# A change to a kernel

A Trainium2 kernel in Tile. Each change is traced through the code before it is run; then its result is given, and at the end why.

## The inputs

From the reference program:

~~~python
D_MODEL = 1024
BATCH = 1
SEQ = 256
DEPTH = 2
N_MIXERS = 2
N_RET_LAYERS = (DEPTH + 1) // 2
N_MLA_LAYERS = DEPTH // 2
MIX_WIDTH = D_MODEL
MEM_LEN = 256
MEM_HEADS = 4
MEM_HEAD_DIM = 64
MEM_WIDTH = MEM_HEADS * MEM_HEAD_DIM
TOK_WIDTH = MIX_WIDTH - MEM_WIDTH
RET_HEADS = 6
RET_DK = 128
RET_DV = TOK_WIDTH // RET_HEADS
RET_CHUNK = 128
RET_IN = 4 * TOK_WIDTH + MEM_WIDTH
MLA_HEADS = 6
MLA_NOPE = 64
MLA_ROPE = 32
MLA_DV = TOK_WIDTH // MLA_HEADS
MLA_Q_RANK = 256
MLA_KV_RANK = 128
MLA_IN = MLA_Q_RANK + MLA_KV_RANK + MLA_ROPE + MEM_WIDTH
MLA_SCALE = (MLA_NOPE + MLA_ROPE) ** -0.5
Q_BLOCK = 128
D_FF = 2816
FFN_RES_WEIGHT = 0.5
ROPE_THETA = 10000.0
NORM_EPS = 1e-6
kernel_name = "hybrid_retention_mla_memory_macaron_encoder"
_drawn_inputs = setup_inputs
def setup_inputs(seed: int = 0) -> dict:
    key = jax.random.key(seed)
    ks = jax.random.split(key, 17)
    f32 = jnp.float32
    def w(k, shape, fan_in):
        return jax.random.normal(k, shape, f32) * (fan_in ** -0.5)
    def gain(k, shape):
        return 1.0 + 0.02 * jax.random.normal(k, shape, f32)
    x = jax.random.normal(ks[0], (BATCH, SEQ, D_MODEL), f32)
    mem = jax.random.normal(ks[1], (BATCH, MEM_LEN, D_MODEL), f32)
    offsets = jax.random.randint(ks[2], (BATCH, 1), 0, 1024, dtype=jnp.int32)
    positions = (offsets + jnp.arange(SEQ, dtype=jnp.int32)[None, :]).astype(jnp.int32)
    base_decay = jnp.log(1.0 - 2.0 ** (-5.0 - jnp.arange(RET_HEADS, dtype=f32)))
    ret_log_decay = base_decay[None, None, :] * (1.0 + 0.05 * jax.random.normal(ks[10], (N_RET_LAYERS, 2, RET_HEADS), f32))
    return {
        "x": x,
        "mem": mem,
        "positions": positions,
        "norm_gains": gain(ks[3], (DEPTH, 6, D_MODEL)),
        "ffn_w_gu": w(ks[4], (DEPTH, 2, D_MODEL, 2 * D_FF), D_MODEL),
        "ffn_w_down": w(ks[5], (DEPTH, 2, D_FF, D_MODEL), D_FF),
        "w_o": w(ks[6], (DEPTH, MIX_WIDTH, D_MODEL), MIX_WIDTH),
        "mem_norm": gain(ks[7], (D_MODEL,)),
        "mem_w_kv": w(ks[8], (DEPTH, D_MODEL, 2 * MEM_WIDTH), D_MODEL),
        "ret_w_in": w(ks[9], (N_RET_LAYERS, D_MODEL, RET_IN), D_MODEL),
        "ret_log_decay": ret_log_decay,
        "ret_head_norm": gain(ks[11], (N_RET_LAYERS, RET_HEADS, RET_DV)),
        "mla_w_in": w(ks[12], (N_MLA_LAYERS, D_MODEL, MLA_IN), D_MODEL),
        "mla_q_norm": gain(ks[13], (N_MLA_LAYERS, MLA_Q_RANK)),
        "mla_kv_norm": gain(ks[14], (N_MLA_LAYERS, MLA_KV_RANK)),
        "mla_w_uq": w(ks[15], (N_MLA_LAYERS, MLA_Q_RANK, MLA_HEADS * (MLA_NOPE + MLA_ROPE)), MLA_Q_RANK),
        "mla_w_ukv": w(ks[16], (N_MLA_LAYERS, MLA_KV_RANK, MLA_HEADS * (MLA_NOPE + MLA_DV)), MLA_KV_RANK),
    }
def setup_inputs(seed=0):
    import zlib
    import numpy as np
    out = dict(_drawn_inputs(seed))
    spreads = {}
    factors = {'mem_norm': 7.669, 'ret_head_norm': 9.759, 'mla_q_norm': 5.77, 'mla_kv_norm': 3.926}
    for name, (base, spread) in spreads.items():
        noise = np.random.default_rng([zlib.crc32(name.encode()), seed]).standard_normal(out[name].shape)
        drawn = base * np.exp(spread * noise) if base else spread * noise
        out[name] = __import__('jax').numpy.asarray(drawn.astype(out[name].dtype))
    for name, factor in factors.items():
        out[name] = (out[name] * factor).astype(out[name].dtype)
    return out
~~~

## The kernel

This version passes the check below. Parts that the changes do not touch are left out, as marked.

~~~python
import math
from contextlib import ExitStack
import concourse.bass as bass
import concourse.tile as tile
from concourse import mybir
from concourse.masks import make_identity
from concourse._compat import with_exitstack
F32 = mybir.dt.float32
BF16 = mybir.dt.bfloat16
F32R = mybir.dt.float32r
I32 = mybir.dt.int32
AF = mybir.ActivationFunctionType
ALU = mybir.AluOpType
AX = mybir.AxisListType
P = 128
DM = 1024
KB = DM // P
FF = 2816
FC = 256
NFC = FF // FC
EPS = 1e-6
RH = 6
MH = 4
TWO_PI = 2.0 * math.pi
@with_exitstack
def kernel_body(ctx, tc, x, mem, positions, norm_gains, ffn_w_gu, ffn_w_down, w_o,
                        mem_norm, mem_w_kv, ret_w_in, ret_log_decay, ret_head_norm,
                        mla_w_in, mla_q_norm, mla_kv_norm, mla_w_uq, mla_w_ukv, inv_freq, out):
    nc = tc.nc
    V, S, G, T = nc.vector, nc.scalar, nc.gpsimd, nc.tensor
    const = ctx.enter_context(tc.tile_pool(name="const", bufs=1))
    wp = ctx.enter_context(tc.tile_pool(name="wp", bufs=9))
    zp = ctx.enter_context(tc.tile_pool(name="zp", bufs=4))
    wk = ctx.enter_context(tc.tile_pool(name="wk", bufs=2))
    sm = ctx.enter_context(tc.tile_pool(name="sm", bufs=3))
    ps = ctx.enter_context(tc.tile_pool(name="ps", bufs=8, space=bass.MemoryType.PSUM))
    ctx.enter_context(tc.manual_schedule(engines={mybir.EngineType.PE}))
    def t2(name, n=512, dt=F32):
        return wk.tile([P, n], dt, name=name, tag="t2", bufs=7)
    def k1(name, n=256, dt=F32):
        return wk.tile([P, n], dt, name=name, tag="k1", bufs=13)
    def esm(name):
        return wk.tile([P, 512], F32, name=name, tag="e", bufs=5)
    def bank():
        return ps.tile([P, 512], F32, name="bank", tag="bank")
    def raw_tile():
        return wp.tile([P, 1024], F32, name="raw", tag="raw", bufs=5)
    def bcast(dst, src):
        nc.scalar.dma_start(out=dst, in_=src.partition_broadcast(P))
    def gain_tile(src, tag):
        g = wk.tile([P, DM], F32, name=tag, tag=tag, bufs=1)
        bcast(g, src)
        return g
    def split(src, hi, lo):
        S.copy(out=hi, in_=src)
        V.tensor_tensor(out=lo, in0=src, in1=hi.bitcast(F32), op=ALU.subtract)
    def weights(src, cols):
        raw = raw_tile()
        dst = raw[:, :cols]
        if len(src.shape) == 3:
            dst = dst.rearrange("p (k n) -> p k n", k=src.shape[1])
        if len(src.shape) == 4:
            dst = dst.rearrange("p (k h n) -> p k h n", k=src.shape[1], h=src.shape[2])
            for k in range(src.shape[1]):
                nc.sync.dma_start(out=dst[:, k], in_=src[:, k])
        else:
            nc.sync.dma_start(out=dst, in_=src)
        wh = wp.tile([P, 1024], F32R, name="wh", tag="wh")
        wl = wp.tile([P, 1024], F32R, name="wl", tag="wl")
        split(raw[:, :cols], wh[:, :cols], wl[:, :cols])
        return wh, wl
    def mm3(dst, ah, al, bh, bl, start, stop):
        T.matmul(out=dst, lhsT=ah, rhs=bh, start=start, stop=False)
        T.matmul(out=dst, lhsT=ah, rhs=bl, start=False, stop=False)
        T.matmul(out=dst, lhsT=al, rhs=bh, start=False, stop=stop)
    def rsqrt(dst, src):
        G.tensor_tensor(out=dst, in0=src, in1=nhalf.broadcast_to(list(src.shape)), op=ALU.pow)
    def rstd_of(halves, scale, eps, tag):
        ss = sm.tile([P, 2], F32, name="ss", tag="ss")
        for i, h in enumerate(halves):
            junk = wk.tile([P, 512], BF16, name="junk", tag="junk", bufs=1)
            S.activation(out=junk[:, :h.shape[1]], in_=h, func=AF.Square, scale=scale,
                         accum_out=ss[:, i:i + 1])
        ms = sm.tile([P, 1], F32, name="ms", tag="ms")
        if len(halves) == 2:
            V.scalar_tensor_tensor(out=ms, in0=ss[:, 0:1], scalar=eps, in1=ss[:, 1:2],
                                   op0=ALU.add, op1=ALU.add)
        else:
            V.tensor_scalar(out=ms, in0=ss[:, 0:1], scalar1=eps, scalar2=None, op0=ALU.add)
        r = sm.tile([P, 1], F32, name=tag, tag=tag)
        rsqrt(r, ms)
        return r
    def transposes(srcs):
        tp = bank()
        for j, s in enumerate(srcs):
            T.transpose(out=tp[:s.shape[1], j * P:(j + 1) * P], in_=s, identity=ident)
        return tp
    def transposed(srcs, dsth, dstl):
        v = transposes(srcs)[:, :len(srcs) * P]
        split(v, dsth, dstl)
    def ztile():
        zh = zp.tile([P, KB * P], F32R, name="zh", tag="zh")
        zl = zp.tile([P, KB * P], F32R, name="zl", tag="zl")
        return zh, zl
    class Z:
        pass
    def halves(a):
        return [a[:, 0:512], a[:, 512:1024]]
    def pre(t, gain):
        z = Z()
        parts = []
        for i in range(2):
            p = t2("z")
            V.tensor_tensor(out=p, in0=halves(xt[t])[i], in1=halves(gain)[i], op=ALU.mult)
            parts.append(p)
        z.r = rstd_of(halves(xt[t]), 1.0 / 32.0, EPS, "rstd")
        def put():
            z.h, z.l = ztile()
            for i in range(2):
                transposed([parts[i][:, j * P:(j + 1) * P] for j in range(4)], halves(z.h)[i], halves(z.l)[i])
        z.put = put
        return z
    def post(t, accs, gain, half, next_gain):
        ys = []
        for i in range(2):
            y = t2("y")
            V.tensor_tensor(out=y, in0=accs[i], in1=halves(gain)[i], op=ALU.mult)
            ys.append(y)
        r = rstd_of(accs, 1.0 / 16.0 if half else 1.0 / 32.0, (4.0 if half else 1.0) * EPS, "prs")
        for i in range(2):
            xx = halves(xt[t])[i]
            V.scalar_tensor_tensor(out=xx, in0=ys[i], scalar=r, in1=xx, op0=ALU.mult, op1=ALU.add)
            if next_gain is None:
                nc.sync.dma_start(out=out[0, t * P:(t + 1) * P, i * 512:(i + 1) * 512], in_=xx)
        return None if next_gain is None else pre(t, next_gain)
    def ffn(l, j, zs, gains, extra=()):
        wgu, wd = ffn_w_gu[l, j], ffn_w_down[l, j]
        gu_w, d_w, act, at = {}, {}, {}, {}
        accs = [[None, None], [None, None]]
        extra = dict(extra)
        def load_gu(c):
            gu_w[c] = [weights(wgu[2 * u * P:(2 * u + 2) * P, :]
                               .rearrange("(k p) (h f) -> p k h f", p=P, h=2)[:, :, :, c * FC:(c + 1) * FC],
                               1024) for u in range(KB // 2)]
        def load_d(c):
            d_w[c] = [weights(wd[c * FC + b * P:c * FC + (b + 1) * P, :], 1024) for b in range(2)]
        def gu(t, c, part=None):
            z = zs[t]
            if c not in gu_w:
                load_gu(c)
            if part != 1:
                act[t, c] = bank()
            p = act[t, c]
            for k in range(KB) if part is None else range(part * 4, part * 4 + 4):
                wh, wl = gu_w[c][k // 2]
                n = slice((k % 2) * 512, (k % 2 + 1) * 512)
                m = slice(k * P, (k + 1) * P)
                mm3(p, z.h[:, m], z.l[:, m], wh[:, n], wl[:, n], k == 0, k == KB - 1)
            if part == 0:
                return
            s = k1("s")
            S.activation(out=s, in_=p[:, 0:FC], func=AF.Silu, scale=z.r)
            a = k1("a")
            V.scalar_tensor_tensor(out=a, in0=p[:, FC:2 * FC], scalar=z.r, in1=s,
                                   op0=ALU.mult, op1=ALU.mult)
            act[t, c] = a
        def tr(t, c):
            a = act.pop((t, c))
            ah, al = k1("ah", FC, F32R), k1("al", FC, F32R)
            transposed([a[:, 0:P], a[:, P:2 * P]], ah, al)
            at[t, c] = ah, al
        def down(t, c, hs=(0, 1)):
            if c not in d_w:
                load_d(c)
            ah, al = at[t, c]
            for i in hs:
                if c == 0:
                    accs[t][i] = bank()
                for b in range(2):
                    wh, wl = d_w[c][b]
                    n = slice(i * 512, (i + 1) * 512)
                    m = slice(b * P, (b + 1) * P)
                    mm3(accs[t][i], ah[:, m], al[:, m], wh[:, n], wl[:, n],
                        c == 0 and b == 0, c == NFC - 1 and b == 1)
        C = NFC - 1
        gu(0, 0)
        gu(0, 1)
        tr(0, 0)
        zs[1].put()
        gu(1, 0)
        down(0, 0)
        tr(0, 1)
        gu(1, 1)
        tr(1, 0)
        down(0, 1)
        gu(0, 2)
        down(1, 0)
        tr(1, 1)
        tr(0, 2)
        gu(1, 2)
        down(1, 1)
        down(0, 2)
        tr(1, 2)
        for c in range(3, C):
            gu(0, c)
            down(1, c - 1)
            tr(0, c)
            gu(1, c)
            if c == 4:
                gain_post, next_gain = gains()
            if c in extra:
                extra[c]()
            if c < C - 1:
                down(0, c)
                tr(1, c)
        gu(0, C)
        down(0, C - 1)
        tr(1, C - 1)
        tr(0, C)
        gu(1, C, 0)
        down(0, C)
        z0 = post(0, accs[0], gain_post, True, next_gain)
        gu(1, C, 1)
        down(1, C - 1, (0,))
        tr(1, C)
        down(1, C - 1, (1,))
# ... lines 227 to 229 left out
    class OutProj:
        def __init__(self, l, cs, order):
            self.l, self.cs, self.order, self.w = l, cs, order, {}
            self.accs = [None, None]
            self.done = [0, 0]
        def __call__(self, t, n=1, last=False):
            blks = self.order[self.done[t]:self.done[t] + n]
            for k in blks:
# ... lines 238 to 241 left out
            ch, cl = self.cs[t]
            its = [(k, i) for i in range(2) for k in blks] if last else [(k, i) for k in blks for i in range(2)]
            for k, i in its:
                wh, wl = self.w[k]
                m = slice(k * P, (k + 1) * P)
                c = slice(i * 512, (i + 1) * 512)
                mm3(self.accs[t][i], ch[:, m], cl[:, m], wh[:, c], wl[:, c],
                    k == self.order[0], k == self.order[-1])
            self.done[t] += len(blks)
    class Mem:
        def __init__(self, l):
            self.l = l
        def load(self, mt):
            if mt == 0:
                self.gain = raw_tile()
                bcast(self.gain, mem_norm)
                self.T = [ztile(), ztile()]
            parts = []
            for i in range(2):
                m_ = t2("m")
                nc.scalar.dma_start(out=m_, in_=mem[0, mt * P:(mt + 1) * P, i * 512:(i + 1) * 512])
                parts.append(m_)
            r = rstd_of(parts, 1.0 / 32.0, EPS, "rstd")
            for i in range(2):
                V.scalar_tensor_tensor(out=parts[i], in0=parts[i], scalar=r, in1=halves(self.gain)[i],
                                       op0=ALU.mult, op1=ALU.mult)
            self.parts = parts
        def put(self, mt):
            for i in range(2):
                tp = transposes([self.parts[i][:, j * P:(j + 1) * P] for j in range(4)])
                sub = lambda a: a.rearrange("p (j m) -> p j m", j=4)[:, :, mt * P:(mt + 1) * P]
                split(tp.rearrange("p (j m) -> p j m", j=4), sub(self.T[i][0]), sub(self.T[i][1]))
        def keys(self):
            self.w = [weights(mem_w_kv[self.l, 2 * u * P:(2 * u + 2) * P, :]
                              .rearrange("(k p) n -> p k n", p=P), 1024) for u in range(4)]
            self.mkT = wk.tile([P, 2, 256], F32, name="mkT", tag="mkT", bufs=1)
            p = bank()
            for b in range(2):
                for k in range(KB):
                    wh, wl = self.w[k // 2]
                    n = slice((k % 2) * 512 + b * P, (k % 2) * 512 + (b + 1) * P)
                    m = slice((k % 4) * 256, (k % 4 + 1) * 256)
                    th, tl = self.T[k // 4]
# ... lines 285 to 287 left out
        def values(self):
            self.mv = wk.tile([P, 2, 256], F32, name="mv", tag="mvv", bufs=1)
            p = bank()
            for mt in range(2):
                for k in range(KB):
                    wh, wl = self.w[k // 2]
                    n = slice((k % 2) * 512 + 256, (k % 2) * 512 + 512)
                    m = slice((k % 4) * 256 + mt * P, (k % 4) * 256 + (mt + 1) * P)
                    th, tl = self.T[k // 4]
                    mm3(p[:, mt * 256:(mt + 1) * 256], th[:, m], tl[:, m], wh[:, n], wl[:, n],
                        k == 0, k == KB - 1)
            S.copy(out=self.mv.rearrange("p b m -> p (b m)"), in_=p)
    def put_T(o, cs, blk):
        for t in range(2):
            m = slice(blk * P, (blk + 1) * P)
            split(o[:, t * P:(t + 1) * P], cs[t][0][:, m], cs[t][1][:, m])
    class Head:
        def __init__(self, scale, q, k, v, rows, done):
            self.scale, self.q, self.k, self.v, self.rows, self.done = scale, q, k, v, rows, done
        def scores(self):
            sc = bank()
            for t in range(2):
                T.matmul(out=sc[:, t * 256:(t + 1) * 256], lhsT=self.q(t), rhs=self.k(), start=True, stop=True)
            v = sc.rearrange("p (n m) -> p n m", n=2)
            nb = sm.tile([P, 2], F32, name="nb", tag="nb")
            V.tensor_reduce(out=nb, in_=v, axis=AX.X, op=ALU.max)
            V.tensor_scalar(out=nb, in0=nb, scalar1=-self.scale, scalar2=None, op0=ALU.mult)
            e = self.e = esm("e")
            su = sm.tile([P, 2], F32, name="su", tag="su")
            for i in range(2):
                S.activation(out=e[:, i * 256:(i + 1) * 256], in_=v[:, i, :], func=AF.Exp, scale=self.scale,
                             bias=nb[:, i:i + 1], accum_out=su[:, i:i + 1])
            rs = sm.tile([P, 2], F32, name="rs", tag="rs")
            V.reciprocal(out=rs, in_=su)
            for i in range(2):
                V.tensor_scalar(out=e[:, i * 256:(i + 1) * 256], in0=e[:, i * 256:(i + 1) * 256],
                                scalar1=rs[:, i:i + 1], scalar2=None, op0=ALU.mult)
        def trans(self):
            tp = transposes([self.e[:, (t * 2 + m) * P:(t * 2 + m + 1) * P] for m in range(2) for t in range(2)])
            self.pT = esm("pT")
            S.copy(out=self.pT, in_=tp)
        def values(self):
            o, rows = self.done[0](), self.rows
            for m in range(2):
                T.matmul(out=o[rows, 0:256], lhsT=self.v(m), rhs=self.pT[:, m * 256:(m + 1) * 256],
                         start=m == 0, stop=m == 1)
            self.done[1](o)
    def mem_heads(mem_kv, qmT, cs):
        res = []
        for pr in range(2):
            hold = []
            def get(hold=hold):
                if not hold:
                    hold.append(bank())
                return hold[0]
            for hh in range(2):
                rows = slice(hh * 64, (hh + 1) * 64)
                res.append(Head(
                    64 ** -0.5,
                    lambda t, rows=rows, pr=pr: qmT[rows, pr, t * P:(t + 1) * P],
                    lambda rows=rows, pr=pr: mem_kv.mkT[rows, pr, :],
                    lambda m, c=(2 * pr + hh) * 64: mem_kv.mv[:, m, c:c + 64],
                    rows,
                    (get, (lambda o, pr=pr: put_T(o, cs, 6 + pr)) if hh else (lambda o: None))))
        return res
    def qm_tile():
        return wk.tile([P, 2, 256], F32, name="qmT", tag="qmT", bufs=1)
    def qm_put(qm, t, qmT):
        tp = transposes([qm[:, 0:P], qm[:, P:2 * P]])
        S.copy(out=qmT[:, :, t * P:(t + 1) * P], in_=tp[:, 0:256].rearrange("p (b q) -> p b q", b=2))
    def project(z, units, width, c0=0):
        p = bank()
        for k in range(KB):
            wh, wl, off = units[k]
            m = slice(k * P, (k + 1) * P)
            n = slice(off + c0, off + c0 + width)
            mm3(p[:, :width], z.h[:, m], z.l[:, m], wh[:, n], wl[:, n], k == 0, k == KB - 1)
        return p
    def rope_tables(n, src, name):
        invb = k1("invb", n)
        bcast(invb, src)
        c1 = 6.28125
        c2 = TWO_PI - c1
        c2 -= c2 % 2 ** -21
        c3 = TWO_PI - c1 - c2
        tabs = []
        for t in range(2):
            ang = k1("ang", n)
            V.tensor_scalar(out=ang, in0=invb, scalar1=posf[:, t:t + 1], scalar2=None, op0=ALU.mult)
            tab = const.tile([P, 2, 2 * n], F32, name=f"{name}{t}")
            for which in range(2):
                kk = k1("kk", n)
                V.tensor_scalar(out=kk, in0=ang, scalar1=1.0 / TWO_PI,
                                scalar2=0.25 if which == 0 else 0.0, op0=ALU.mult, op1=ALU.add)
                V.tensor_scalar(out=kk, in0=kk, scalar1=12582912.0, scalar2=None, op0=ALU.add)
                V.tensor_scalar(out=kk, in0=kk, scalar1=-12582912.0, scalar2=None, op0=ALU.add)
                rr = k1("rr", n)
                prev = ang
                for cst in (c1, c2, c3):
                    V.scalar_tensor_tensor(out=rr, in0=kk, scalar=-cst, in1=prev, op0=ALU.mult, op1=ALU.add)
                    prev = rr
                if which == 0:
                    V.tensor_scalar(out=rr, in0=rr, scalar1=math.pi / 2, scalar2=None, op0=ALU.add)
                lim = 3.1415925
                V.tensor_scalar(out=rr, in0=rr, scalar1=lim, scalar2=-lim, op0=ALU.min, op1=ALU.max)
                if which == 0:
                    S.activation(out=tab[:, 0, 0:n], in_=rr, func=AF.Sin)
                    V.tensor_copy(out=tab[:, 0, n:2 * n], in_=tab[:, 0, 0:n])
                else:
                    S.activation(out=tab[:, 1, n:2 * n], in_=rr, func=AF.Sin)
                    V.tensor_scalar(out=tab[:, 1, 0:n], in0=tab[:, 1, n:2 * n], scalar1=-1.0, scalar2=None,
                                    op0=ALU.mult)
            tabs.append(tab)
        return tabs
    def rope(src, dst, heads, half, tab, tmp):
        c = tab[:, 0, :].unsqueeze(1).broadcast_to([P, heads, 2 * half])
        s0 = tab[:, 1, 0:half].unsqueeze(1).broadcast_to([P, heads, half])
        s1 = tab[:, 1, half:2 * half].unsqueeze(1).broadcast_to([P, heads, half])
        V.tensor_tensor(out=tmp[:, :, 0:half], in0=src[:, :, half:2 * half], in1=s0, op=ALU.mult)
        V.tensor_tensor(out=tmp[:, :, half:2 * half], in0=src[:, :, 0:half], in1=s1, op=ALU.mult)
        V.tensor_tensor(out=dst, in0=src, in1=c, op=ALU.mult)
        V.tensor_tensor(out=dst, in0=dst, in1=tmp, op=ALU.add)
    def heads_view(a, h):
        return a.rearrange("p (h d) -> p h d", h=h)
    def retention(zs, mkv, gains):
        w = ret_w_in[0]
        units = {}
        def load(key):
            if key in units:
                return units[key]
            kind, g = key
            res = []
            for u in range(4):
                rows = w[2 * u * P:(2 * u + 2) * P, :]
                if kind == "qm":
                    wh, wl = weights(rows[:, 3072:3328].rearrange("(k p) n -> p k n", p=P), 512)
                    width = 256
                else:
                    base = 0 if kind == "qk" else 1536
                    wh, wl = weights(rows[:, base:base + 1536].rearrange("(k p) (h f) -> p k h f", p=P, h=2)
                                     [:, :, :, g * 256:(g + 1) * 256], 1024)
                    width = 512
                res += [(wh, wl, 0), (wh, wl, width)]
            units[key] = res
            return res
        vs, gs, qkT, qr_, pTs, ypair, yns = {}, {}, {}, {}, {}, {}, {}
        cs = [None, None]
        def qk(g, t):
            p = project(zs[t], load(("qk", g)), 512)
            q = t2("qk")
            S.activation(out=q, in_=p, func=AF.Copy, scale=zs[t].r)
            qr, tmp = t2("qr"), t2("tmp")
            rope(heads_view(q, 4), heads_view(qr, 4), 4, 64, rtab[t], heads_view(tmp, 4))
            qr_[g, t] = qr
        def qk_put(g, t):
            if t == 0:
                qkT[g] = wk.tile([P, 4, 256], F32, name="qkT", tag="A", bufs=2)
            tp = transposes([qr_[g, t][:, j * P:(j + 1) * P] for j in range(4)])
            S.copy(out=qkT[g][:, :, t * P:(t + 1) * P], in_=heads_view(tp, 4))
        def vg(g, t):
            r = zs[t].r
            p = project(zs[t], load(("vg", g)), 512)
            v = k1("v")
            S.activation(out=v, in_=p[:, 0:256], func=AF.Copy, scale=r)
            vs[g, t] = v
            nr = sm.tile([P, 1], F32, name="nr", tag="nr")
            V.tensor_scalar(out=nr, in0=r, scalar1=-1.0, scalar2=None, op0=ALU.mult)
            ex = k1("ex")
            S.activation(out=ex, in_=p[:, 256:512], func=AF.Exp, scale=nr)
            gg = k1("g")
            V.scalar_tensor_tensor(out=gg, in0=p[:, 256:512], scalar=r, in1=hnorm[:, g * 256:(g + 1) * 256],
                                   op0=ALU.mult, op1=ALU.mult)
            V.tensor_scalar(out=ex, in0=ex, scalar1=1.0, scalar2=None, op0=ALU.add)
            V.reciprocal(out=ex, in_=ex)
            V.tensor_tensor(out=gg, in0=gg, in1=ex, op=ALU.mult)
            gs[g, t] = gg
        def scores(g):
            for hh in range(2):
                h = 2 * g + hh
                dec = wk.tile([P, 512], F32, name="dec", tag="dec", bufs=2)
                V.tensor_scalar(out=dec, in0=dB, scalar1=lgb[:, RH + h:RH + h + 1], scalar2=None, op0=ALU.mult)
                V.scalar_tensor_tensor(out=dec, in0=dA, scalar=lgb[:, h:h + 1], in1=dec,
                                       op0=ALU.mult, op1=ALU.add)
                S.activation(out=dec, in_=dec, func=AF.Exp)
                sc = bank()
                for s in range(2):
                    T.matmul(out=sc[:, s * 256:(s + 1) * 256], lhsT=qkT[g][:, 2 + hh, s * P:(s + 1) * P],
                             rhs=qkT[g][:, hh, :], start=True, stop=True)
                pT = esm("pTr")
                V.scalar_tensor_tensor(out=pT, in0=sc, scalar=P ** -0.5, in1=dec, op0=ALU.mult, op1=ALU.mult)
                pTs[g, hh] = pT
        def values(g):
            yp = bank()
            for hh in range(2):
                for t in range(2):
                    for s in range(2):
                        T.matmul(out=yp[:, t * 256 + hh * P:t * 256 + (hh + 1) * P],
                                 lhsT=pTs[g, hh][:, s * 256 + t * P:s * 256 + (t + 1) * P],
                                 rhs=vs[g, s][:, hh * P:(hh + 1) * P], start=s == 0, stop=s == 1)
            for t in range(2):
                mv_ = sm.tile([P, 2, 2], F32, name="mv", tag="mv")
                for hh in range(2):
                    st = sm.tile([P, 6], F32, name="st", tag="st")
                    V.bn_stats(out=st, in_=yp[:, t * 256 + hh * P:t * 256 + (hh + 1) * P])
                    V.bn_aggr(out=mv_[:, hh, :], in_=st)
                ve = sm.tile([P, 2], F32, name="ve", tag="ve")
                V.tensor_scalar(out=ve, in0=mv_[:, :, 1], scalar1=EPS, scalar2=None, op0=ALU.add)
                rs = sm.tile([P, 2], F32, name="lrs", tag="lrs")
                rsqrt(rs, ve)
                yn = k1("yn")
                for hh in range(2):
                    V.tensor_scalar(out=yn[:, hh * P:(hh + 1) * P],
                                    in0=yp[:, t * 256 + hh * P:t * 256 + (hh + 1) * P],
                                    scalar1=mv_[:, hh, 0:1], scalar2=rs[:, hh:hh + 1],
                                    op0=ALU.subtract, op1=ALU.mult)
                V.tensor_tensor(out=yn, in0=yn, in1=gs[g, t], op=ALU.mult)
                yns[g, t] = yn
        def y_put(g, t):
            sl = slice(g * 256, (g + 1) * 256)
            yn = yns[g, t]
            transposed([yn[:, 0:P], yn[:, P:2 * P]], cs[t][0][:, sl], cs[t][1][:, sl])
        qms = {}
        def qm(t):
            p = project(zs[t], load(("qm", 0)), 256)
            qms[t] = k1("qm")
            S.activation(out=qms[t], in_=p[:, 0:256], func=AF.Copy, scale=zs[t].r)
        mkv.keys()
        zs[0].put()
        mkv.values()
        qm(0)
        qk(0, 0)
        zs[1].put()
        qmT = qm_tile()
        qm_put(qms[0], 0, qmT)
        qm(1)
# ... lines 523 to 525 left out
        M = mem_heads(mkv, qmT, cs)
        hnorm = raw_tile()[:, 0:RH * P]
        bcast(hnorm, ret_head_norm[0].rearrange("h d -> (h d)"))
        qk_put(0, 0)
        vg(0, 0)
        dd = raw_tile()
        di = t2("di", 512, I32)
        G.iota(out=di, pattern=[[-P, 2], [1, 256]], base=0, channel_multiplier=-1)
        dA, dB = dd[:, 0:512], dd[:, 512:1024]
        V.tensor_copy(out=dA, in_=di)
        V.tensor_scalar(out=dB, in0=dA, scalar1=-1.0, scalar2=0.0, op0=ALU.mult, op1=ALU.max)
        V.tensor_scalar(out=dA, in0=dA, scalar1=0.0, scalar2=None, op0=ALU.max)
        M[0].scores()
        qk_put(0, 1)
        vg(0, 1)
        M[1].scores()
        scores(0)
# ... lines 543 to 547 left out
        qk_put(1, 0)
        vg(1, 0)
        M[0].values()
        M[1].values()
        M[2].scores()
        qk_put(1, 1)
        y_put(0, 0)
        y_put(0, 1)
        vg(1, 1)
        M[3].scores()
        scores(1)
        gain_post, next_gain = gains()
        qk(2, 0)
        M[2].trans()
# ... lines 562 to 564 left out
        qk_put(2, 0)
        vg(2, 0)
        M[2].values()
        M[3].values()
        qk_put(2, 1)
        y_put(1, 0)
        y_put(1, 1)
        vg(2, 1)
        scores(2)
        W = OutProj(0, cs, [0, 1, 6, 7, 2, 3, 4, 5])
        W(0, 4)
# ... lines 576 to 579 left out
        W(1, 1)
        W(0, 2, True)
        z0 = post(0, W.accs[0], gain_post, False, next_gain)
        y_put(2, 1)
        W(1, 2)
        W(1, 2, True)
        z1 = post(1, W.accs[1], gain_post, False, next_gain)
        return [z0, z1]
    def mla(zs, mkv, gains):
        NQ = 416
        SC = 96 ** -0.5
        gc = wk.tile([P, 384], F32, name="gc", tag="dec", bufs=2)
        bcast(gc[:, 0:256], mla_q_norm[0])
        bcast(gc[:, 256:384], mla_kv_norm[0])
        qT = wk.tile([P, RH, 256], F32, name="mqT", tag="A", bufs=2)
        kT = wk.tile([P, RH, 256], F32, name="mkTT", tag="A", bufs=2)
# ... lines 596 to 599 left out
        def lat(t):
# ... lines 601 to 612 left out
            kr = krs[t] = wk.tile([P, 32], F32, name="kr", tag="kr", bufs=2)
            krt = wk.tile([P, 96], F32, name="krt", tag="krt", bufs=2)
            rope(heads_view(la[:, 384:416], 1), heads_view(kr, 1), 1, 16, mtab[t], heads_view(krt[:, 0:32], 1))
            lats[t] = cn
        def lat_put(t):
            cTs[t] = [k1("cT", 256, F32R) for _ in range(4)]
            cn = lats[t]
            transposed([cn[:, j * P:(j + 1) * P] for j in range(2)], cTs[t][0], cTs[t][1])
            transposed([cn[:, 256:384]], cTs[t][2][:, 0:P], cTs[t][3][:, 0:P])
        def qm(t):
            p = project(zs[t], units, 256, NQ)
            qms[t] = k1("qm")
            S.activation(out=qms[t], in_=p[:, 0:256], func=AF.Copy, scale=zs[t].r)
        def up_q(t, i):
# ... lines 627 to 634 left out
            qs = qs_[t, i] = wk.tile([P, 3, 96], F32, name="qs", tag="s2", bufs=2)
            S.copy(out=qs, in_=heads_view(p[:, :288], 3))
            tmp = wk.tile([P, 96], F32, name="krt", tag="krt", bufs=2)
            rope(qs[:, :, 64:96], qs[:, :, 64:96], 3, 16, mtab[t], heads_view(tmp, 3))
        def q_put(t, i):
            tp = transposes([qs_[t, i][:, j, :] for j in range(3)])
            S.copy(out=qT[0:96, 3 * i:3 * i + 3, t * P:(t + 1) * P], in_=heads_view(tp[0:96, 0:384], 3))
        def up_kv(t, i):
# ... lines 643 to 653 left out
            ks = ks_[t, i] = wk.tile([P, 2, 96], F32, name="ks", tag="s2", bufs=2)
# ... lines 655 to 658 left out
        def k_put(t, i):
            tp = transposes([ks_[t, i][:, j, :] for j in range(2)])
            S.copy(out=kT[0:96, 2 * i:2 * i + 2, t * P:(t + 1) * P], in_=heads_view(tp[0:96, 0:256], 2))
# ... lines 662 to 676 left out
        M = mem_heads(mkv, qmT, cs)
# ... lines 678 to 706 left out
        def head(h):
            return Head(SC, lambda t: qT[0:96, h, t * P:(t + 1) * P], lambda: kT[0:96, h, :],
                        lambda m: vv[m, h // 2][:, (h % 2) * P:(h % 2 + 1) * P], slice(0, P),
                        (bank, lambda o: put_T(o, cs, h)))
        H = M + [head(h) for h in range(RH)]
        W = OutProj(1, cs, [6, 7, 0, 1, 2, 3, 4, 5])
# ... lines 713 to 725 left out
        W(1, 1)
        W(0, 2, True)
        z0 = post(0, W.accs[0], gain_post, False, next_gain)
        W(1, 2)
        W(1, 2, True)
        z1 = post(1, W.accs[1], gain_post, False, next_gain)
        return [z0, z1]
    ident = const.tile([P, P], F32, name="ident")
    nhalf = const.tile([P, 1], F32, name="nhalf")
    xt = [const.tile([P, DM], F32, name=f"x{t}") for t in range(2)]
    for t in range(2):
        for i in range(2):
            nc.sync.dma_start(out=halves(xt[t])[i], in_=x[0, t * P:(t + 1) * P, i * 512:(i + 1) * 512])
        if t == 0:
            g0 = gain_tile(norm_gains[0, 0], "gpre")
    make_identity(nc, ident)
    V.memset(nhalf, -0.5)
    def gpre(l, j):
        return gain_tile(norm_gains[l, j], "gpre")
    def gpost(l, j):
        return gain_tile(norm_gains[l, j], "gpost")
    zs = [pre(0, g0), pre(1, g0)]
    posf = const.tile([P, 2], F32, name="posf")
    lgb = const.tile([P, 2 * RH], F32, name="lgb")
    mtab, rtab = [], []
    def tables():
        posi = const.tile([P, 2], I32, name="posi")
        nc.scalar.dma_start(out=posi, in_=positions.rearrange("o (t p) -> p (o t)", p=P))
        V.tensor_copy(out=posf, in_=posi)
        rtab.extend(rope_tables(64, inv_freq[0:64], "rtab"))
        mtab.extend(rope_tables(16, inv_freq[64:80], "mtab"))
        bcast(lgb, ret_log_decay[0].rearrange("a h -> (a h)"))
    def mem_extra(m):
        def first():
            m.load(0)
        def second():
            m.put(0)
            m.load(1)
        def third():
            m.put(1)
        return {6: first, 7: second, 8: third}
    zs[0].put()
    m0 = Mem(0)
    zs = ffn(0, 0, zs, lambda: (gpost(0, 1), gpre(0, 2)), {3: tables, **mem_extra(m0)})
    zs = retention(zs, m0, lambda: (gpost(0, 3), gpre(0, 4)))
    zs[0].put()
    zs = ffn(0, 1, zs, lambda: (gpost(0, 5), gpre(1, 0)))
    zs[0].put()
    m1 = Mem(1)
    zs = ffn(1, 0, zs, lambda: (gpost(1, 1), gpre(1, 2)), mem_extra(m1))
    zs = mla(zs, m1, lambda: (gpost(1, 3), gpre(1, 4)))
    zs[0].put()
    ffn(1, 1, zs, lambda: (gpost(1, 5), None))
_INS = ['x', 'mem', 'positions', 'norm_gains', 'ffn_w_gu', 'ffn_w_down', 'w_o', 'mem_norm', 'mem_w_kv',
        'ret_w_in', 'ret_log_decay', 'ret_head_norm', 'mla_w_in', 'mla_q_norm', 'mla_kv_norm',
        'mla_w_uq', 'mla_w_ukv']
_OUTS = [((1, 256, 1024), 'float32')]
def kernel(**inputs):
# ... lines 784 to 787 left out
    from concourse.bass_utils import run_bass_kernel_spmd as _run
    nc = _bacc.Bacc("TRN2", target_bir_lowering=False, num_devices=1)
    arrays, args = {}, []
    ins = {name: _np.ascontiguousarray(inputs[name]) for name in _INS}
    def inv(dim):
        e = _np.arange(0, dim, 2, dtype=_np.float32) / _np.float32(dim)
        return _np.float32(1.0) / _np.power(_np.float32(10000.0), e)
    ins["inv_freq"] = _np.concatenate([inv(128), inv(32)]).astype(_np.float32)
    for name, a in ins.items():
        arrays[f"in_{name}_dram"] = a
        args.append(nc.dram_tensor(f"in_{name}_dram", a.shape, _mybir.dt.from_np(a.dtype), kind="ExternalInput").ap())
    for i, (shape, dtype) in enumerate(_OUTS):
        dt = _mybir.dt.from_np(_np.dtype(dtype))
        args.append(nc.dram_tensor(f"out_{i}_dram", shape, dt, kind="ExternalOutput").ap())
# ... lines 802 to 807 left out
~~~

## The check

Each version is built for the chip and then run in the instruction-level simulator with its race detector on. The run must end, and the outputs must be finite and agree with the reference within bounds. A version can fail by a data race, a semaphore race, a deadlock, NaN or inf, wrong values, a read of memory that it has not written, or a refusal by the build. The simulator fills memory that was never written with NaN and refuses most reads of bytes that still belong to an earlier tile. Tile gives a tile its slot at its first write; tiles of one tag take their slots in the order in which the code first writes them, while other ready work may be reordered; a deadlock over slots is found when the kernel is built. The race detector takes semaphore waits and drains, with what follows from them, as order. Queue order serves between TensorE's matmuls and transposes, except in the row-tile case below; on another engine it does not order a compute instruction's write after an earlier compute instruction's read, whatever the distance. It also counts as data races, when nothing orders them, two engines on one PSUM bank and 32-partition quadrant, reads included; two matmuls from different row tiles of one tiling mode into one bank and quadrant; and two Pool instructions in which different Q7 cores both read or both write the same 16 partitions, the cores being counted from each operand's start partition. A wait on an engine's compute instruction covers its earlier compute instructions. Most reads of SBUF or PSUM bytes last written under another tensor's name are refused, padding included.

## Change 1, to the kernel above

~~~diff
--- before.py
+++ after.py
@@ -46,7 +46,7 @@
     def raw_tile():
         return wp.tile([P, 1024], F32, name="raw", tag="raw", bufs=5)
     def bcast(dst, src):
-        nc.scalar.dma_start(out=dst, in_=src.partition_broadcast(P))
+        nc.sync.dma_start(out=dst, in_=src.partition_broadcast(P))
     def gain_tile(src, tag):
         g = wk.tile([P, DM], F32, name=tag, tag=tag, bufs=1)
         bcast(g, src)
@@ -113,11 +113,11 @@
             p = t2("z")
             V.tensor_tensor(out=p, in0=halves(xt[t])[i], in1=halves(gain)[i], op=ALU.mult)
             parts.append(p)
-        z.r = rstd_of(halves(xt[t]), 1.0 / 32.0, EPS, "rstd")
         def put():
             z.h, z.l = ztile()
             for i in range(2):
                 transposed([parts[i][:, j * P:(j + 1) * P] for j in range(4)], halves(z.h)[i], halves(z.l)[i])
+            z.r = rstd_of(halves(xt[t]), 1.0 / 32.0, EPS, "rstd")
         z.put = put
         return z
     def post(t, accs, gain, half, next_gain):
@@ -133,7 +133,7 @@
             if next_gain is None:
                 nc.sync.dma_start(out=out[0, t * P:(t + 1) * P, i * 512:(i + 1) * 512], in_=xx)
         return None if next_gain is None else pre(t, next_gain)
-    def ffn(l, j, zs, gains, extra=()):
+    def ffn(l, j, zs, gains, extra=(), first=False):
         wgu, wd = ffn_w_gu[l, j], ffn_w_down[l, j]
         gu_w, d_w, act, at = {}, {}, {}, {}
         accs = [[None, None], [None, None]]
@@ -183,25 +183,37 @@
                     mm3(accs[t][i], ah[:, m], al[:, m], wh[:, n], wl[:, n],
                         c == 0 and b == 0, c == NFC - 1 and b == 1)
         C = NFC - 1
-        gu(0, 0)
-        gu(0, 1)
-        tr(0, 0)
-        zs[1].put()
-        gu(1, 0)
-        down(0, 0)
-        tr(0, 1)
-        gu(1, 1)
-        tr(1, 0)
-        down(0, 1)
-        gu(0, 2)
-        down(1, 0)
-        tr(1, 1)
-        tr(0, 2)
-        gu(1, 2)
-        down(1, 1)
-        down(0, 2)
-        tr(1, 2)
-        for c in range(3, C):
+        if first:
+            gu(0, 0)
+            zs[1].put()
+            gu(1, 0, 0)
+            tr(0, 0)
+            gu(1, 0, 1)
+            c0 = 1
+            down(0, 0)
+            tr(1, 0)
+        else:
+            gu(0, 0)
+            gu(0, 1, 0)
+            tr(0, 0)
+            zs[1].put()
+            gu(0, 1, 1)
+            gu(1, 0)
+            tr(0, 1)
+            down(0, 0)
+            gu(1, 1)
+            tr(1, 0)
+            down(0, 1)
+            gu(0, 2)
+            down(1, 0)
+            tr(1, 1)
+            tr(0, 2)
+            gu(1, 2)
+            down(1, 1)
+            down(0, 2)
+            tr(1, 2)
+            c0 = 3
+        for c in range(c0, C):
             gu(0, c)
             down(1, c - 1)
             tr(0, c)
@@ -259,7 +271,7 @@
             parts = []
             for i in range(2):
                 m_ = t2("m")
-                nc.scalar.dma_start(out=m_, in_=mem[0, mt * P:(mt + 1) * P, i * 512:(i + 1) * 512])
+                nc.sync.dma_start(out=m_, in_=mem[0, mt * P:(mt + 1) * P, i * 512:(i + 1) * 512])
                 parts.append(m_)
             r = rstd_of(parts, 1.0 / 32.0, EPS, "rstd")
             for i in range(2):
@@ -363,42 +375,45 @@
             n = slice(off + c0, off + c0 + width)
             mm3(p[:, :width], z.h[:, m], z.l[:, m], wh[:, n], wl[:, n], k == 0, k == KB - 1)
         return p
-    def rope_tables(n, src, name):
-        invb = k1("invb", n)
-        bcast(invb, src)
+    NI = 64 + 16
+    def rope_angles():
+        posi = sm.tile([P, 2], I32, name="posi", tag="posi", bufs=1)
+        nc.sync.dma_start(out=posi, in_=positions.rearrange("o (t p) -> p (o t)", p=P))
+        posf = sm.tile([P, 2], F32, name="posf", tag="posf", bufs=1)
+        V.tensor_copy(out=posf, in_=posi)
+        invb = k1("invb", NI)
+        nc.sync.dma_start(out=invb, in_=inv_freq.partition_broadcast(P))
         c1 = 6.28125
         c2 = TWO_PI - c1
         c2 -= c2 % 2 ** -21
         c3 = TWO_PI - c1 - c2
-        tabs = []
+        ang, kk, rr = t2("ang", 2 * NI), t2("kk", 4 * NI), t2("rr", 4 * NI)
         for t in range(2):
-            ang = k1("ang", n)
-            V.tensor_scalar(out=ang, in0=invb, scalar1=posf[:, t:t + 1], scalar2=None, op0=ALU.mult)
-            tab = const.tile([P, 2, 2 * n], F32, name=f"{name}{t}")
-            for which in range(2):
-                kk = k1("kk", n)
-                V.tensor_scalar(out=kk, in0=ang, scalar1=1.0 / TWO_PI,
-                                scalar2=0.25 if which == 0 else 0.0, op0=ALU.mult, op1=ALU.add)
-                V.tensor_scalar(out=kk, in0=kk, scalar1=12582912.0, scalar2=None, op0=ALU.add)
-                V.tensor_scalar(out=kk, in0=kk, scalar1=-12582912.0, scalar2=None, op0=ALU.add)
-                rr = k1("rr", n)
-                prev = ang
-                for cst in (c1, c2, c3):
-                    V.scalar_tensor_tensor(out=rr, in0=kk, scalar=-cst, in1=prev, op0=ALU.mult, op1=ALU.add)
-                    prev = rr
-                if which == 0:
-                    V.tensor_scalar(out=rr, in0=rr, scalar1=math.pi / 2, scalar2=None, op0=ALU.add)
-                lim = 3.1415925
-                V.tensor_scalar(out=rr, in0=rr, scalar1=lim, scalar2=-lim, op0=ALU.min, op1=ALU.max)
-                if which == 0:
-                    S.activation(out=tab[:, 0, 0:n], in_=rr, func=AF.Sin)
-                    V.tensor_copy(out=tab[:, 0, n:2 * n], in_=tab[:, 0, 0:n])
-                else:
-                    S.activation(out=tab[:, 1, n:2 * n], in_=rr, func=AF.Sin)
-                    V.tensor_scalar(out=tab[:, 1, 0:n], in0=tab[:, 1, n:2 * n], scalar1=-1.0, scalar2=None,
-                                    op0=ALU.mult)
-            tabs.append(tab)
-        return tabs
+            V.tensor_scalar(out=ang[:, t * NI:(t + 1) * NI], in0=invb, scalar1=posf[:, t:t + 1], scalar2=None,
+                            op0=ALU.mult)
+        for i, shift in enumerate((0.25, 0.0)):
+            V.tensor_scalar(out=kk[:, i * 2 * NI:(i + 1) * 2 * NI], in0=ang, scalar1=1.0 / TWO_PI,
+                            scalar2=shift, op0=ALU.mult, op1=ALU.add)
+        V.tensor_scalar(out=kk, in0=kk, scalar1=12582912.0, scalar2=None, op0=ALU.add)
+        V.tensor_scalar(out=kk, in0=kk, scalar1=-12582912.0, scalar2=None, op0=ALU.add)
+        for i in range(2):
+            sl = slice(i * 2 * NI, (i + 1) * 2 * NI)
+            V.scalar_tensor_tensor(out=rr[:, sl], in0=kk[:, sl], scalar=-c1, in1=ang, op0=ALU.mult, op1=ALU.add)
+        for c in (c2, c3):
+            V.scalar_tensor_tensor(out=rr, in0=kk, scalar=-c, in1=rr, op0=ALU.mult, op1=ALU.add)
+        V.tensor_scalar(out=rr[:, 0:2 * NI], in0=rr[:, 0:2 * NI], scalar1=math.pi / 2, scalar2=None, op0=ALU.add)
+        lim = 3.1415925
+        V.tensor_scalar(out=rr, in0=rr, scalar1=lim, scalar2=-lim, op0=ALU.min, op1=ALU.max)
+        return rr
+    def rope_tables(rr):
+        v = rr.rearrange("p (w t n) -> p w t n", w=2, t=2)
+        for t in range(2):
+            for tabs, n0, n in ((rtab, 0, 64), (mtab, 64, 16)):
+                tab = const.tile([P, 2, 2 * n], F32, name=f"tab{n}_{t}")
+                S.activation(out=tab[:, :, n:2 * n], in_=v[:, :, t, n0:n0 + n], func=AF.Sin)
+                V.tensor_copy(out=tab[:, 0, 0:n], in_=tab[:, 0, n:2 * n])
+                V.tensor_scalar(out=tab[:, 1, 0:n], in0=tab[:, 1, n:2 * n], scalar1=-1.0, scalar2=None, op0=ALU.mult)
+                tabs.append(tab)
     def rope(src, dst, heads, half, tab, tmp):
         c = tab[:, 0, :].unsqueeze(1).broadcast_to([P, heads, 2 * half])
         s0 = tab[:, 1, 0:half].unsqueeze(1).broadcast_to([P, heads, half])
@@ -450,31 +465,47 @@
             v = k1("v")
             S.activation(out=v, in_=p[:, 0:256], func=AF.Copy, scale=r)
             vs[g, t] = v
-            nr = sm.tile([P, 1], F32, name="nr", tag="nr")
-            V.tensor_scalar(out=nr, in0=r, scalar1=-1.0, scalar2=None, op0=ALU.mult)
-            ex = k1("ex")
-            S.activation(out=ex, in_=p[:, 256:512], func=AF.Exp, scale=nr)
+            rh = sm.tile([P, 1], F32, name="rh", tag="rh")
+            V.tensor_scalar(out=rh, in0=r, scalar1=0.5, scalar2=None, op0=ALU.mult)
+            th = k1("th")
+            S.activation(out=th, in_=p[:, 256:512], func=AF.Tanh, scale=rh)
             gg = k1("g")
-            V.scalar_tensor_tensor(out=gg, in0=p[:, 256:512], scalar=r, in1=hnorm[:, g * 256:(g + 1) * 256],
+            V.scalar_tensor_tensor(out=gg, in0=p[:, 256:512], scalar=rh, in1=hnorm[:, g * 256:(g + 1) * 256],
                                    op0=ALU.mult, op1=ALU.mult)
-            V.tensor_scalar(out=ex, in0=ex, scalar1=1.0, scalar2=None, op0=ALU.add)
-            V.reciprocal(out=ex, in_=ex)
-            V.tensor_tensor(out=gg, in0=gg, in1=ex, op=ALU.mult)
+            V.scalar_tensor_tensor(out=gg, in0=th, scalar=1.0, in1=gg, op0=ALU.add, op1=ALU.mult)
             gs[g, t] = gg
+        dist = []
+        def distances():
+            di = t2("di", 3 * P, I32)
+            G.iota(out=di, pattern=[[1, 3 * P]], base=-P, channel_multiplier=-1)
+            d = raw_tile()
+            V.tensor_copy(out=d[:, 0:3 * P], in_=di)
+            V.tensor_scalar(out=d[:, 384:512], in0=d[:, P:2 * P], scalar1=0.0, scalar2=None, op0=ALU.max)
+            V.tensor_scalar(out=d[:, 512:640], in0=d[:, P:2 * P], scalar1=-1.0, scalar2=0.0, op0=ALU.mult, op1=ALU.max)
+            dist.append(d)
+        def decay(h):
+            d = dist[0]
+            dec = wk.tile([P, 3 * P], F32, name="dec", tag="dec", bufs=2)
+            arg = dec[:, P:2 * P]
+            V.tensor_scalar(out=arg, in0=d[:, 512:640], scalar1=lgb[:, RH + h:RH + h + 1], scalar2=None, op0=ALU.mult)
+            V.scalar_tensor_tensor(out=arg, in0=d[:, 384:512], scalar=lgb[:, h:h + 1], in1=arg,
+                                   op0=ALU.mult, op1=ALU.add)
+            S.activation(out=dec[:, 0:P], in_=d[:, 0:P], func=AF.Exp, scale=nlgb[:, h:h + 1])
+            S.activation(out=dec[:, 2 * P:3 * P], in_=d[:, 2 * P:3 * P], func=AF.Exp, scale=lgb[:, h:h + 1])
+            S.activation(out=arg, in_=arg, func=AF.Exp)
+            return dec
         def scores(g):
             for hh in range(2):
-                h = 2 * g + hh
-                dec = wk.tile([P, 512], F32, name="dec", tag="dec", bufs=2)
-                V.tensor_scalar(out=dec, in0=dB, scalar1=lgb[:, RH + h:RH + h + 1], scalar2=None, op0=ALU.mult)
-                V.scalar_tensor_tensor(out=dec, in0=dA, scalar=lgb[:, h:h + 1], in1=dec,
-                                       op0=ALU.mult, op1=ALU.add)
-                S.activation(out=dec, in_=dec, func=AF.Exp)
+                dec = decay(2 * g + hh)
                 sc = bank()
                 for s in range(2):
                     T.matmul(out=sc[:, s * 256:(s + 1) * 256], lhsT=qkT[g][:, 2 + hh, s * P:(s + 1) * P],
                              rhs=qkT[g][:, hh, :], start=True, stop=True)
                 pT = esm("pTr")
-                V.scalar_tensor_tensor(out=pT, in0=sc, scalar=P ** -0.5, in1=dec, op0=ALU.mult, op1=ALU.mult)
+                for s in range(2):
+                    V.scalar_tensor_tensor(out=pT[:, s * 256:(s + 1) * 256], in0=sc[:, s * 256:(s + 1) * 256],
+                                           scalar=P ** -0.5, in1=dec[:, P - s * P:3 * P - s * P],
+                                           op0=ALU.mult, op1=ALU.mult)
                 pTs[g, hh] = pT
         def values(g):
             yp = bank()
@@ -494,12 +525,13 @@
                 V.tensor_scalar(out=ve, in0=mv_[:, :, 1], scalar1=EPS, scalar2=None, op0=ALU.add)
                 rs = sm.tile([P, 2], F32, name="lrs", tag="lrs")
                 rsqrt(rs, ve)
+                nm = sm.tile([P, 2], F32, name="nm", tag="nm")
+                V.scalar_tensor_tensor(out=nm, in0=mv_[:, :, 0], scalar=-1.0, in1=rs, op0=ALU.mult, op1=ALU.mult)
                 yn = k1("yn")
                 for hh in range(2):
-                    V.tensor_scalar(out=yn[:, hh * P:(hh + 1) * P],
-                                    in0=yp[:, t * 256 + hh * P:t * 256 + (hh + 1) * P],
-                                    scalar1=mv_[:, hh, 0:1], scalar2=rs[:, hh:hh + 1],
-                                    op0=ALU.subtract, op1=ALU.mult)
+                    S.activation(out=yn[:, hh * P:(hh + 1) * P],
+                                 in_=yp[:, t * 256 + hh * P:t * 256 + (hh + 1) * P],
+                                 func=AF.Identity, scale=rs[:, hh:hh + 1], bias=nm[:, hh:hh + 1])
                 V.tensor_tensor(out=yn, in0=yn, in1=gs[g, t], op=ALU.mult)
                 yns[g, t] = yn
         def y_put(g, t):
@@ -515,8 +547,8 @@
         zs[0].put()
         mkv.values()
         qm(0)
+        zs[1].put()
         qk(0, 0)
-        zs[1].put()
         qmT = qm_tile()
         qm_put(qms[0], 0, qmT)
         qm(1)
@@ -528,13 +560,7 @@
         bcast(hnorm, ret_head_norm[0].rearrange("h d -> (h d)"))
         qk_put(0, 0)
         vg(0, 0)
-        dd = raw_tile()
-        di = t2("di", 512, I32)
-        G.iota(out=di, pattern=[[-P, 2], [1, 256]], base=0, channel_multiplier=-1)
-        dA, dB = dd[:, 0:512], dd[:, 512:1024]
-        V.tensor_copy(out=dA, in_=di)
-        V.tensor_scalar(out=dB, in0=dA, scalar1=-1.0, scalar2=0.0, op0=ALU.mult, op1=ALU.max)
-        V.tensor_scalar(out=dA, in0=dA, scalar1=0.0, scalar2=None, op0=ALU.max)
+        distances()
         M[0].scores()
         qk_put(0, 1)
         vg(0, 1)
@@ -551,9 +577,9 @@
         M[1].values()
         M[2].scores()
         qk_put(1, 1)
+        vg(1, 1)
         y_put(0, 0)
         y_put(0, 1)
-        vg(1, 1)
         M[3].scores()
         scores(1)
         gain_post, next_gain = gains()
@@ -567,9 +593,9 @@
         M[2].values()
         M[3].values()
         qk_put(2, 1)
+        vg(2, 1)
         y_put(1, 0)
         y_put(1, 1)
-        vg(2, 1)
         scores(2)
         W = OutProj(0, cs, [0, 1, 6, 7, 2, 3, 4, 5])
         W(0, 4)
@@ -740,21 +766,22 @@
             g0 = gain_tile(norm_gains[0, 0], "gpre")
     make_identity(nc, ident)
     V.memset(nhalf, -0.5)
+    S.activation(out=sm.tile([P, 1], F32, name="warm", tag="ms"), in_=nhalf, func=AF.Silu)
     def gpre(l, j):
         return gain_tile(norm_gains[l, j], "gpre")
     def gpost(l, j):
         return gain_tile(norm_gains[l, j], "gpost")
     zs = [pre(0, g0), pre(1, g0)]
-    posf = const.tile([P, 2], F32, name="posf")
     lgb = const.tile([P, 2 * RH], F32, name="lgb")
+    nlgb = const.tile([P, RH], F32, name="nlgb")
     mtab, rtab = [], []
+    angles = []
     def tables():
-        posi = const.tile([P, 2], I32, name="posi")
-        nc.scalar.dma_start(out=posi, in_=positions.rearrange("o (t p) -> p (o t)", p=P))
-        V.tensor_copy(out=posf, in_=posi)
-        rtab.extend(rope_tables(64, inv_freq[0:64], "rtab"))
-        mtab.extend(rope_tables(16, inv_freq[64:80], "mtab"))
+        angles.append(rope_angles())
+    def tables2():
+        rope_tables(angles.pop())
         bcast(lgb, ret_log_decay[0].rearrange("a h -> (a h)"))
+        V.tensor_scalar(out=nlgb, in0=lgb[:, RH:2 * RH], scalar1=-1.0, scalar2=None, op0=ALU.mult)
     def mem_extra(m):
         def first():
             m.load(0)
@@ -766,7 +793,7 @@
         return {6: first, 7: second, 8: third}
     zs[0].put()
     m0 = Mem(0)
-    zs = ffn(0, 0, zs, lambda: (gpost(0, 1), gpre(0, 2)), {3: tables, **mem_extra(m0)})
+    zs = ffn(0, 0, zs, lambda: (gpost(0, 1), gpre(0, 2)), {3: tables, 4: tables2, **mem_extra(m0)}, first=True)
     zs = retention(zs, m0, lambda: (gpost(0, 3), gpre(0, 4)))
     zs[0].put()
     zs = ffn(0, 1, zs, lambda: (gpost(0, 5), gpre(1, 0)))
~~~

### Trace

1. The diff, in order.
- `bcast` and the `mem` loads move from the scalar queue to the sync queue.
- `pre`: `z.r` (tag `rstd`, 3 slots) is now computed inside `put`.
- `ffn`: new flag `first`; two opening orders; the loop starts at `c0` = 1 or 3. This touches banks and tags `wh`/`wl`, `raw`, `k1`.
- Rope: one angle pass into `rr` [P,320], then four tables `tab64_t`, `tab16_t`; `posi` and `posf` move to `sm`.
- `vg`: exp and reciprocal become tanh, with `rh` and `th`.
- Decay: `d` (raw tile, 640 columns) and `dec` [P,384].
- `values`: the normalisation moves to ScalarE with a bias `nm`.
- Retention order: `zs[1].put()` precedes `qk(0, 0)`; `vg(g,1)` precedes the two `y_put`s.
- Setup: a `warm` activation, `nlgb`, and `tables`/`tables2` at c=3 and c=4.

2. Queue moves. Can a DMA overtake something it needs? The gain tiles have one buffer, and Tile emits the wait on earlier readers whichever engine issues. Sync and scalar are both HWDGE, and the Trainium skill's DMA page says they run on the same 16 engines, so the issuer is not itself an order. Neither form casts, so both remain legal. A sync DMA waiting for `gpost` waits for the previous `post`, which precedes it.

3. `z.r` in `put`. Does `xt[t]` change between `pre` and `put`? After its load from `x` in the setup, `xt[t]` is written only by `xx` in `post(t, ...)`, and `pre(t, next_gain)` follows that write; the next `post(t)` comes after the block that uses this z. `post(1)` writes only `xt[1]`. The same bytes are read.
Is `z.r` read before it is set? Each printed use (`gu`, `qk`, `vg`, `qm`) follows a matmul on `z.h`, which the same `put` sets. `lat` is partly left out; its printed companions project from z too. Live `rstd` tiles in an ffn with memory: z0, z1, and one from `load`, released by its own product before the second `load` must have it. Three slots hold.

4. First ffn order. `gu(0,0)`, `put(1)`, `gu(1,0,0)`, `tr(0,0)`, `gu(1,0,1)`, `down(0,0)`, `tr(1,0)`, then c=1: `gu(0,1)`, `down(1,0)`, `tr(0,1)`, `gu(1,1)`, `down(0,1)`, `tr(1,1)`. Each `down(t,c)` has its `tr(t,c)` earlier. Middle trip c=5 is the old steady state. At c=9, `if c < C - 1` is false; `down(0, C - 1)` and `tr(1, C - 1)` follow the loop. No chunk is skipped or doubled.

5. Split `gu`. Part 0 takes k 0–3 with start at k=0 in a fresh bank and returns before Silu; part 1 skips `bank()` and takes k 4–7 with stop. `tr(0,0)` runs between them in another bank. The PSUM page limits a `first_mm` clear to its own 2 KiB bank, so the open sum keeps its bits. The same holds in the other branch, where `gu(0,1,0)` stays open across `tr(0,0)` and `put(1)`: an activation bank, a transpose bank and two more for `put`, well under 8.

6. `wh` slots (9), since PE order is fixed. First branch: gu0 takes 4, d0 takes 2, gu1 wants 4, making 10; one gu0 slot must free, and both readers `gu(0,0)` and `gu(1,0)` precede `gu(0,1)`. Other branch: gu0 + gu1 = 8, d0 makes 10 at `down(0,0)`; `gu(1,0)` is now already issued before it, so gu0 frees. Then d1 after `gu(1,1)`: 4+2+2 = 8; gu2: 4 freed by gu1, 8 again. d2 comes at `down(0,2)`, after `down(1,0)` and `down(1,1)` release d0 and d1. No cycle.

7. `k1` (13). In the other branch `tr(0,1)` precedes `down(0,0)`: ah/al(0,0), ah/al(0,1), a(1,0), plus passing s and a, at most 7. In retention with `vg(1,1)` before `y_put(0,*)`: even if the placement of `values(0)` (left out) kept every g=0 tile, v and g for four pairs are 8, two yn and one th make 11.

8. Rope. `rr` is filled as column i·160 + t·80 + n. First, i=0: all of `kk[:,0:160]` with shift 0.25; last, i=1: `[160:320]` with 0.0. Both halves are written before the whole-tile rounding. `rr` gets ang − c1·kk, then c2 and c3; π/2 is added to columns 0–159 only. The view `(w t n)`, w=2, t=2 gives n=80, matching. The Sin output `tab[:, :, n:2 * n]` is [P,2,n], input [P,2,n]. Row 0 lower is copied, row 1 lower is the negative: the old table, every byte written. `rtab` and `mtab` are bound before `tables2` runs; each receives t=0 then t=1. `ang`, `kk`, `rr` use three of seven `t2` slots; the z parts are freed by the puts. `rr` is last read at c=4, ahead of `load(0)` at c=6.

9. Decay. iota gives d[j] = j − 128 − p. The slice for s=0 is `dec[:,128:384]`, so n − p; for s=1 `dec[:,0:256]`, so n − 128 − p: the old pattern. Is the sign ever mixed in the outer blocks? j<128 gives −255..−1, so exp(d·nlgb) with nlgb = −lgb[RH+h] is correct; j≥256 gives 1..255, so lgb[h]. The middle block uses columns 384–639, written by the two max lines. Columns 640–1023 are never read. `lgb` and `nlgb` are filled at c=4 of the first ffn, before retention.

10. Gate. 0.5·r·p·norm·(1+tanh(r·p/2)) equals r·p·sigmoid(r·p)·norm. `rh` has three slots and is consumed within the call; `v`, `th`, `g` replace `v`, `ex`, `g` one for one.

11. `values`. scale rs and bias −mean·rs give (y − mean)·rs. ScalarE now reads bank `yp` while VectorE's `bn_stats` for t=1 reads it: a collision? The skill counts read against read as a collision, but Tile serialises two engines on one bank of a tensor. `rs` comes from Pool and is read by VectorE and ScalarE; both are tracked tile reads. Operands are [P,1] pointers, legal for activation.

12. `warm` reads `nhalf` after its memset and writes a `ms` slot that nothing reads; it is released at once. Space: `dec` shrinks by 256 bytes per partition over two slots in all for data 1024 bytes; that needs correction: 128 columns × 4 × 2 = 1024 bytes saved, while `nm` and `nlgb` add tens.

13. No fault was found. The riskiest new access is ScalarE reading `yp` beside VectorE, closed by the bank serialisation; next is the delayed `z.r`, closed by `z.h` being set in the same `put`. The forecast is a pass, with residual doubt over slots in the left-out lines.

Verdict before the run: it passes the check (chance of passing: 86 in 100).

### Result

The version passed the check.

## Why change 1 passed

A near version deadlocked:

~~~text
DeadlockException: Deadlock detected!
Tile wh_3383 (needed by I-3385, InstTensorCopy from kernel.py::55) is waiting for a slot of tag 'wh' (without tag= or offset=, a tile's tag is its name) of pool 'wp' (bufs=9); all of that tag's slots are held by wh_3232, wh_3239, wh_3246, wh_3253, wh_3289, wh_3296, wh_3303, wh_3310, wh_3377.
Tile gpost_5487 (needed by I-5488, InstDMACopy from kernel.py::49) is waiting for a slot of tag 'gpost' (without tag= or offset=, a tile's tag is its name) of pool 'wk' (bufs=1); all of that tag's slots are held by gpost_3895.
[cut]
~~~

From that version to this one:

~~~diff
--- before.py
+++ after.py
@@ -197,9 +197,9 @@
             gu(0, 1, 0)
             tr(0, 0)
+            zs[1].put()
             gu(0, 1, 1)
-            zs[1].put()
-            down(0, 0)
             gu(1, 0)
             tr(0, 1)
+            down(0, 0)
             gu(1, 1)
             tr(1, 0)
~~~

The easiest place to break is the `else` opening of `ffn`, where `wh` has nine slots and the PE runs in code order.

`gu(0, 0)` fills four `wh` tiles and `gu(0, 1, 0)` four more. `down(0, 0)` loads two through `load_d`, so ten are wanted. One of the first four must be released, and their last reader is `gu(1, 0)`.

The line that keeps this right is `gu(1, 0)` standing before `down(0, 0)`: its matmuls need only tiles already loaded and `zs[1].put()`, so they finish and free four slots.

The near version put `down(0, 0)` ahead of `gu(1, 0)`. Its message shows `wh_3383` waiting while nine tiles are held: a run of four, a second run of four, and `wh_3377`. These are likely the two `gu` sets and the first `down` tile. `down(0, 0)` then waits for a slot that only the later `gu(1, 0)` can release. The `gpost_5487` wait is likely a consequence.

The rule comes from the code (`bufs=9`, `manual_schedule` on PE) and the message. Moving `zs[1].put()` does not decide it, since in both versions it precedes `gu(1, 0)`.

On a chip. No chip run of this version is shown, and a pass in the simulator leaves that open.

The trace in hindsight. The forecast was right. Step 6 decided it: it counts 4 + 4 + 2 = 10 against nine slots and closes the count with `gu(1,0)` "already issued before it". That is exactly what the near version lacked.

Step 12 is false at "shrinks by 256 bytes per partition": 128 columns of four bytes are 512 per slot; the 1024 saved over two slots, given next, is right. Step 13 ranks the `yp` reads as riskiest, although the near run shows the `wh` order was the tight place.

Step 3 leaned on left-out parts of `lat`, and step 7 counted a worst case for the unseen place of `values(0)`. The pass settles both doubts, and the slot doubt of step 13, for the build and simulator.

To carry over. When a change reorders matmul stages under a fixed PE order, count the weight tiles live at each load against the tag's slots, and check that the last reader of the oldest tiles is issued before the stage that needs one slot more.
